# A change to a kernel

A Trainium2 kernel in raw Bass. Each change is traced through the code before it is run; then its result is given, and at the end why.

## The inputs

From the reference program:

~~~python
D_MODEL = 1024
BATCH = 1
SEQ = 256
DEPTH = 2
GRID_W = 64
N_MIXERS = 4
GROUP_WIDTH = D_MODEL // N_MIXERS
HEAD_DIM = 64
Q_BLOCK = 128
EPS = 1e-6
NA_HEADS = GROUP_WIDTH // HEAD_DIM
NA_WIN_ROWS = 8
NA_WIN_COLS = 16
DIFF_HEADS = GROUP_WIDTH // HEAD_DIM
DIFF_QK_DIM = HEAD_DIM // 2
DIFF_V_DIM = HEAD_DIM
GQA_HEADS = GROUP_WIDTH // HEAD_DIM
GQA_KV_HEADS = GQA_HEADS // 2
ROPE_THETA = 10000.0
MLA_HEADS = GROUP_WIDTH // HEAD_DIM
MLA_Q_LORA = GROUP_WIDTH
MLA_KV_LORA = GROUP_WIDTH // 2
MLA_NOPE_DIM = HEAD_DIM
MLA_ROPE_DIM = HEAD_DIM // 2
MLA_V_DIM = HEAD_DIM
D_FF = -(-8 * D_MODEL // (3 * 256)) * 256
IN_SIZES = (
    NA_HEADS * HEAD_DIM, NA_HEADS * HEAD_DIM, NA_HEADS * HEAD_DIM,
    DIFF_HEADS * 2 * DIFF_QK_DIM, DIFF_HEADS * 2 * DIFF_QK_DIM, DIFF_HEADS * DIFF_V_DIM,
    GQA_HEADS * HEAD_DIM, GQA_KV_HEADS * HEAD_DIM, GQA_KV_HEADS * HEAD_DIM,
    MLA_Q_LORA, MLA_KV_LORA, MLA_ROPE_DIM,
)
IN_WIDTH = sum(IN_SIZES)
DEPTH_2 = 4
def setup_inputs(seed=0):
    out = dict(first_inputs(seed))
    for name, value in second_inputs(seed + 1).items():
        if name != "x":
            out[name + "_2"] = value
    return out
def setup_inputs(seed=0):
    import zlib
    import numpy as np
    out = dict(_drawn_inputs(seed))
    spreads = {}
    factors = {'diff_lambda_q2': 3.659,
     'gqa_q_norm': 7.432,
     'gqa_k_norm': 7.125,
     'mla_q_norm': 6.372,
     'mla_kv_norm': 3.713,
     'ada_b_2': 2.767,
     'norm_gain_2': 3.075,
     'swa_sinks_2': 8.0,
     'gla_b_gate_2': 8.0,
     'gla_head_norm_2': 8.0}
    for name, (base, spread) in spreads.items():
        noise = np.random.default_rng([zlib.crc32(name.encode()), seed]).standard_normal(out[name].shape)
        drawn = base * np.exp(spread * noise) if base else spread * noise
        out[name] = __import__('jax').numpy.asarray(drawn.astype(out[name].dtype))
    for name, factor in factors.items():
        out[name] = (out[name] * factor).astype(out[name].dtype)
    return out
~~~

## The kernel

This version passes the check below. Parts that the changes do not touch are left out, as marked.

~~~python
import math
from contextlib import ExitStack
import numpy as np
import concourse.bass as bass
from concourse import mybir
P = 128
D = 1024
SEQ = 256
NT = SEQ // P
KT = D // P
HD = 64
DFF = 2816
NF = DFF // P
GRID = 64
DEPTH1, DEPTH2 = 2, 4
# ... lines 16 to 26 left out
SIZES1 = [{9: KT * 160}.get(u, UNIT) for u in W_IN1] + [UNIT] * (4 + FFN_UNITS)
IN2 = {"swa": [UNIT] * 6, "gla": [KT * 16] + [UNIT] * 12, "fox": [KT * 16] + [UNIT] * 12}
# ... lines 29 to 35 left out
ADA_LAYERS = 4
class Plan:
    def __init__(self, units, counts, begin, turns, lead, lo_at=None, pairs_to=-1):
        quarters = [(j, p, n) for j, n in enumerate(list(units) + [4] * 4) for p in range(n)]
        quarters[0:8] = [(int(up[0]), int(up[1]), 4) for up in lead.split()]
        assert sum(counts) == len(quarters)
        self.quarters, self.unit_end, at = {}, {}, 0
        for h, n in enumerate(counts):
            self.quarters[h] = [(j, p) for j, p, _ in quarters[at:at + n]]
            for i, (j, p, last) in enumerate(quarters[at:at + n]):
# ... lines 46 to 88 left out
NCOL2 = DEPTH2 * 16 + 1
WORK = 10560
def build(nc, wts, ada, ada_b, x_in, c_row, rel_bias, col1, row1, gain_mix, gain_ffn, col2, row2,
# ... lines 92 to 95 left out
    with ctx:
        def sb(name, shape, dt=f32):
            return ctx.enter_context(nc.sbuf_tensor(name, shape, dt))
        def sem(name):
            return ctx.enter_context(nc.semaphore(name))
# ... lines 101 to 108 left out
        hhi = sb("hhi", [P, KT, SEQ], f32r)
        hlo = sb("hlo", [P, KT, SEQ], f32r)
# ... lines 111 to 124 left out
        mod = sb("mod", [P, ADA_LAYERS, 48])
        acol = sb("acol", [P, 16])
# ... lines 127 to 153 left out
        psy = ctx.enter_context(nc.psum_tensor("psy", [P, 4, 512], f32))
        ps8 = psy[:].rearrange("p b (c n) -> p (b c) n", c=2)
# ... lines 156 to 162 left out
        hw = fold(w(1024, KT * SEQ), KT, SEQ)
# ... lines 164 to 185 left out
        ada_loaded = [sem(f"ada_loaded{i}") for i in range(2)]
        ada_used = [sem(f"ada_used{i}") for i in range(2)]
        ada_done = sem("ada_done")
        hi_done = sem("hi_done")
        lo_done = sem("lo_done")
        unit_mm = sem("unit_mm")
        bank_free = sem("bank_free")
        x_ready = sem("x_ready")
        std_ready = sem("std_ready")
        y_ready = sem("y_ready")
        xn_ready = sem("xn_ready")
        tr_done = sem("tr_done")
        hhi_done = sem("hhi_done")
        h_ready = sem("h_ready")
        ystd_ready = sem("ystd_ready")
        m_tr = sem("m_tr")
        m_hi = sem("m_hi")
        m_lo = sem("m_lo")
        pcol_loaded = sem("pcol_loaded")
        prow_loaded = sem("prow_loaded")
        ysq_ready = sem("ysq_ready")
        gain_loaded = sem("gain_loaded")
        bias_spread = sem("bias_spread")
        na_loaded = sem("na_loaded")
        silu_done = sem("silu_done")
        a_ready = sem("a_ready")
# ... lines 212 to 282 left out
        def last_unit(l, c):
            return isinstance(l, int) and l == DEPTH1 and c >= BASE2[DEPTH2 - 1] + (
                len(IN2[KINDS2[DEPTH2 - 1]]) + 4 + FFN_UNITS)
# ... lines 286 to 325 left out
        def _(sp):
# ... lines 327 to 348 left out
            for n in range(DEPTH2):
# ... lines 350 to 372 left out
        def _(pool):
# ... lines 374 to 377 left out
            for l in range(DEPTH1):
                if l > 0:
                    pool.wait_ge(h_ready, 16 * l)
                pool.dma_start(pcol[:, l], col1[l]).then_inc(pcol_loaded, 16)
                pool.dma_start(prow[:], row1[l].partition_broadcast(P)).then_inc(prow_loaded, 16)
                if l == 0:
                    pool.wait_ge(h_ready, 8)
# ... lines 385 to 387 left out
                    pool.dma_start(mod[:], ada_b).then_inc(pool_loads, 16)
# ... lines 389 to 409 left out
            for g4 in range(4):
# ... lines 411 to 414 left out
                nc.gpsimd.tensor_tensor(first, rows4[:, :, 0:P], own, ALU.add)
                nc.gpsimd.tensor_tensor(rows4[:, :, P:], rows4[:, :, P:], later, ALU.add).then_inc(fox_sum, 1)
                pool.wait_ge(fox_sum, g4 + 1)
                nc.gpsimd.tensor_tensor(rows4[:, :, 0:P], rows4[:, :, 0:P], later, ALU.add)
                nc.gpsimd.tensor_tensor(first, first, mask, ALU.add)
                nc.gpsimd.tensor_tensor(rows4[:, :, P:], rows4[:, :, P:], mask, ALU.add).then_inc(fox_tab, 1)
            pool.wait_ge(h_ready, 8 * (2 * (DEPTH1 + 2) + 2))
            pool.dma_start(nab[:, 0:D], final_gain[0].partition_broadcast(P)).then_inc(gain_loaded, 16)
        mm = nc.tensor.matmul
        def pe_unit_cols(pe, c, bank, n=2):
            k = part_of(c)
            width = n * P
            for cc in range(n):
                for kt in range(KT):
                    cols = slice(kt * width + cc * P, kt * width + cc * P + P)
                    for j, (a, h) in enumerate(((whi[:, k], hhi), (whi[:, k], hlo), (wlo[:, k], hhi))):
                        last = mm(psu[:, bank, cc * SEQ:(cc + 1) * SEQ], a[:, cols], h[:, kt, :],
                                  start=(kt == 0 and j == 0), stop=(kt == KT - 1 and j == 2))
            return last
        def pe_lead_cols(pe, l, c, banks, q):
            pe.wait_ge(lo_done, unit_no(l, c) + 1)
            for i, (u, kt) in enumerate([(0, 0), (0, 1), (1, 0), (0, 2), (0, 3), (1, 1), (0, 4), (0, 5), (1, 2), (0, 6), (0, 7)]
                                        + [(1, kt) for kt in range(3, KT)]):
                if i == 2:
                    pe.wait_ge(lo_done, unit_no(l, c + 1) + 1)
                if u == 0:
                    pe.wait_ge(h_ready, 8 * q + kt + 1)
                k = part_of(c + u)
                for cc in range(2):
                    cols = slice(kt * 256 + cc * P, kt * 256 + cc * P + P)
                    for j, (a, h) in enumerate(((whi[:, k], hhi), (whi[:, k], hlo), (wlo[:, k], hhi))):
                        last = mm(psu[:, banks[u], cc * SEQ:(cc + 1) * SEQ], a[:, cols], h[:, kt, :],
                                  start=(kt == 0 and cc == 0 and j == 0), stop=(kt == KT - 1 and j == 2), skip_group_check=True)
                if kt == KT - 1:
                    last.then_inc(unit_mm, 1)
        def pe_lead_quarter(pe, l, c, j, part, kind, q, width=256):
            if part == (2 if (l, c) == (0, 0) else 0):
                pe.wait_ge(lo_done, unit_no(l, c) + 1)
            if part == 0:
                if (l, c) == (0, 0):
                    pe.wait_ge(opening_lo, 1)
                if j == 1:
                    pe.wait_ge(h_ready if q < 2 * DEPTH1 else hhi_done, 8 * q + 4)
            k = part_of(c)
            for kt in (2 * part, 2 * part + 1):
                if j == 0:
                    pe.wait_ge(h_ready, 8 * q + max(kt + 1, 2))
                for half in range(2 if width > P else 1):
                    toks = slice(half * P, half * P + P)
                    cols = slice(kt * width + half * P, kt * width + min(half * P + P, width))
                    for p, (a, h) in enumerate(((whi[:, k], hhi), (whi[:, k], hlo), (wlo[:, k], hhi))):
                        start, stop = kt == 0 and half == 0 and p == 0, kt == KT - 1 and p == 2
# ... lines 467 to 474 left out
        def pe_cols_part(pe, c, cc, kts, o, width=256):
            k = part_of(c)
            for kt in kts:
                cols = slice(kt * width + cc * P, kt * width + min(cc * P + P, width))
                for j, (a, h) in enumerate(((whi[:, k], hhi), (whi[:, k], hlo), (wlo[:, k], hhi))):
                    last = mm(o, a[:, cols], h[:, kt, :], start=(kt == 0 and j == 0), stop=(kt == KT - 1 and j == 2))
            return last
        def pe_rows_part(pe, c, t, kts, width, o):
            k = part_of(c)
            toks = slice(t * P, t * P + P)
            for kt in kts:
                for j, (h, a) in enumerate(((hhi, whi[:, k]), (hlo, whi[:, k]), (hhi, wlo[:, k]))):
                    last = mm(o, h[:, kt, toks], a[:, kt * width:(kt + 1) * width],
                              start=(kt == 0 and j == 0), stop=(kt == KT - 1 and j == 2))
# ... lines 489 to 504 left out
        def pe_turn(pe, g, m, bank=1):
# ... lines 506 to 532 left out
        def act_turn(act, l, c, m, g, bank=1):
# ... lines 534 to 536 left out
            nc.scalar.copy(ahi[:, m % 4], psu[:, bank, 0:SEQ]).then_inc(m_hi, 1)
        def dve_turn(dve, m, g, bank=1):
            dve.wait_ge(m_hi, 8 * g + m + 1)
            nc.vector.tensor_tensor(alo[:, m % 4], psu[:, bank, 0:SEQ], ahi[:, m % 4].bitcast(f32), ALU.subtract).then_inc(m_lo, 1)
        def pe_norm(pe, m, q, idle=0, ahead=4):
            def turned(kt, t):
                return mm(ps8[:, kt, t * P:(t + 1) * P], x[:, t, kt * P:(kt + 1) * P], rows[:, t, 0:P],
                          start=True, stop=True)
            for _ in range(idle):
                mm(fold(psu[:, 1], 4, P), zeros[:], zeros[:].unsqueeze(1).to_broadcast([P, 4, P]), start=True, stop=True)
            pe.wait_ge(xn_ready, NT * m + 1)
            for kt in range(ahead):
                turned(kt, 0)
            pe.wait_ge(xn_ready, NT * m + 2)
            for kt in range(KT):
                turned(kt, 1).then_inc(tr_done, 1)
                if kt % 2 == 1:
                    for k in range(ahead + kt - 1, min(ahead + kt + 1, KT)):
                        turned(k, 0)
# ... lines 556 to 648 left out
        def act_copy(act, I0, items, plan, h):
            k = plan.transpose(h)
            if k is not None:
# ... lines 652 to 655 left out
                nc.scalar.copy(probT[:, k % 2, lo:], pso[:, lo:]).then_inc(pt_ready, 1)
        def act_exp(act, I0, items, plan, h):
            k = plan.score(h)
            if k is not None:
# ... lines 660 to 665 left out
                if it["sink"] is not None:
                    nc.scalar.activation(esink[:, k % 4], nmax[:, k % 4], ACT.Exp, bias=it["sink"])
                for t, span in enumerate(spans(it)):
                    last = nc.scalar.activation(prob[:, k % 2, span], src[:, span], ACT.Exp, bias=nmax[:, k % 4, t:t + 1],
                                                scale=1.0 if plain else -1.0,
                                                accum_out=psum_[:, k % 4, t:t + 1])
                last.then_inc(p_ready, 1)
        def dve_divide(dve, I0, it, k):
            dve.wait_ge(o_done, I0 + k + 1)
            if it["sink"] is not None:
                nc.vector.tensor_tensor(psum_[:, k % 4], psum_[:, k % 4], esink[:, k % 4], ALU.add)
# ... lines 677 to 679 left out
            if it["pair"] == 1:
                nc.vector.tensor_scalar(rsum[:, k % 4], rsum[:, k % 4], lamt[:, 4:5], None, ALU.mult)
# ... lines 682 to 684 left out
            last = nc.vector.tensor_tensor(dst, fold(psm[:, 0:P], NT, HD), rsum[:, k % 4].unsqueeze(2).to_broadcast([P, NT, HD]),
                                           ALU.mult)
            if it["pair"] == 1:
                nc.vector.drain()
                last = nc.vector.tensor_tensor(o, o, dst, ALU.subtract)
            last.then_inc(o_evac, 1)
        def dve_negated(dve, I0, it, k, src):
# ... lines 692 to 698 left out
            for t, span in enumerate(spans(it)):
                last = nc.vector.tensor_tensor_reduce(prob[:, k % 2, span], src[:, span], it["table"](t), -it["slope"],
                                                      it["nsink"] if it["nsink"] is not None else 3.0e38,
                                                      ALU.add, ALU.min, nmax[:, k % 4, t:t + 1])
# ... lines 703 to 720 left out
        def act_hi(act, l, c, i=0, first=False):
# ... lines 722 to 729 left out
            nc.scalar.copy(whi[:, part_of(c), 0:n], raw[:, slot_of(c), 0:n]).then_inc(hi_done, 1)
        def dve_lo(dve, l, c, i=0, quarters=(0, 4)):
            if last_unit(l, c + TURN * i if isinstance(i, int) else c):
                return
            n = size_of(l, c)
            cols = slice(n * quarters[0] // 4, n * quarters[1] // 4)
            dve.wait_ge(hi_done, unit_no(l, c, i) + 1)
            last = nc.vector.tensor_tensor(wlo[:, part_of(c), cols], raw[:, slot_of(c), cols],
                                           whi[:, part_of(c), cols].bitcast(f32), ALU.subtract)
            if quarters[1] == 4:
                last.then_inc(lo_done, 1)
        def act_logs():
            nc.scalar.preload_act_table_set("natural_log_exp_and_others")
        def act_table(func):
            nc.scalar.activation(spare[:], epsc[:], func)
        def act_mean(t, half, src, junk, sums, to):
            first = nc.scalar.activation(junk, src, ACT.Square, accum_out=sums)
            nc.scalar.drain()
            if half == 0:
# ... lines 749 to 755 stand in the diff
                if t == 0 and m <= 2 * DEPTH1:
                    if m == 0:
                        act.wait_ge(x_loaded[t], 16)
                    else:
                        act.wait_ge(x_ready, 4 * m + 2 * t + 2)
                    nc.scalar.activation(rows[:, t], x[:, t], ACT.Square, accum_out=ss[:, 2 * t:2 * t + 1])
                    nc.scalar.drain()
                    nc.scalar.activation(sd[:, t:t + 1], ss[:, 2 * t:2 * t + 1], ACT.Sqrt, bias=epsc[:], scale=1.0 / D).then_inc(std_ready, 1)
                    continue
                for half in range(2):
# ... lines 766 to 772 left out
        def act_norm1(act, q, gain, between=None):
            for ks in PAIRS:
                act.wait_ge(tr_done, 8 * q + ks[-1] + 1)
                for k in ks:
                    nc.scalar.activation(hhi[:, k], ps8[:, k], ACT.Identity, scale=gain[:, k:k + 1], bias=zcol[:]).then_inc(hhi_done, 1)
                if between is not None:
                    between(act, ks)
        def dve_split1(dve, q, l, gain, between=None):
            dve.wait_ge(pcol_loaded, 16 * (l + 1))
            for ks in PAIRS:
                dve.wait_ge(hhi_done, 8 * q + ks[-1] + 1)
                for k in ks:
                    nc.vector.scalar_tensor_tensor(out=hlo[:, k], in0=ps8[:, k], scalar=gain[:, k:k + 1], in1=hhi[:, k].bitcast(f32),
                                                   op0=ALU.mult, op1=ALU.subtract).then_inc(h_ready, 1)
# ... lines 787 to 810 stand in the diff
                nc.vector.tensor_tensor(wlo[:, 0, 1024:2048], raw[:, 0, 1024:2048], whi[:, 0, 1024:2048].bitcast(f32),
                                        ALU.subtract).then_inc(lo_done, 1)
            if ks == (2, 3):
                dve_lo(dve, 0, 1)
        def dve_scale(dve, m, t):
            dve.wait_ge(std_ready, NT * m + t + 1)
            nc.vector.reciprocal(rs[:, t:t + 1], sd[:, t:t + 1])
            nc.vector.drain()
            nc.vector.tensor_scalar(rows[:, t, 0:P], ident[:], rs[:, t:t + 1], None, ALU.mult).then_inc(xn_ready, 1)
        def dve_root_scales(dve, m, l, c):
            dve_scale(dve, m, 0)
            dve_lo(dve, l, c, quarters=(2, 3))
            dve_scale(dve, m, 1)
            dve_lo(dve, l, c, quarters=(3, 4))
# ... lines 825 to 837 left out
        def dve_post(dve, m, l, c):
            dve_lo(dve, l, c, quarters=(0, 2))
            dve.wait_ge(gain_loaded, 16 * (m + 1))
            def gained(b):
                cols = slice(b % 2 * 512, b % 2 * 512 + 512)
                dve.wait_ge(ysq_ready, 4 * m + b + 1)
                nc.vector.tensor_tensor(rows[:, b // 2, cols], psy[:, b], gain[:, cols], ALU.mult)
            def update(t):
# ... lines 846 to 848 left out
                for half in range(2):
                    cols = slice(half * 512, half * 512 + 512)
                    nc.vector.scalar_tensor_tensor(out=x[:, t, cols], in0=rows[:, t, cols], scalar=rs[:, 2 + t:3 + t],
                                                   in1=x[:, t, cols], op0=ALU.mult, op1=ALU.add).then_inc(x_ready, 1)
# ... lines 853 to 881 left out
        def dve_ada(dve, a, s, half):
            dve.wait_ge(ada_loaded[half], 16 * (a * STEPS + s + 1))
            for j in range(2):
                tile = ada_raw[:, half, j * D:(j + 1) * D]
                last = nc.vector.tensor_tensor_reduce(tile, tile, cvec[:], 1.0, 0.0, ALU.mult, ALU.add,
# ... lines 887 to 890 left out
            if isinstance(s, int) and isinstance(a, int):
                o = mod[:, a, 4 * s:4 * s + 4]
            else:
                o = mod[:].rearrange("p a c -> p (a c)")[:, bass.ds(a * 48 + 4 * s, 4)]
            nc.vector.drain()
            nc.vector.tensor_tensor(o, o, ada_part[:], ALU.add).then_inc(ada_done, 1)
        def dve_ffn(dve, l, c0, n, par, a):
            def activations(f, bank, aslot):
                dve.wait_ge(silu_done, n * NF + f + 1)
                nc.vector.tensor_tensor(a32[:, bank], sg[:, bank], psu[:, bank, SEQ:2 * SEQ], ALU.mult).then_inc(bank_free, 1)
# ... lines 901 to 903 left out
                nc.vector.tensor_tensor(alo[:, aslot], a32[:, bank], ahi[:, aslot].bitcast(f32), ALU.subtract).then_inc(a_ready, 1)
            for j in range(2):
                activations(j, par if j == 0 else 1 - par, j)
                dve_lo(dve, l, c0 + j + SPLIT)
                if a is not None:
                    dve_ada(dve, a, 1, j)
            def last_step(i, k, c):
# ... lines 911 to 913 left out
                dve_lo(dve, l, c + SPLIT, i)
# ... lines 915 to 918 left out
                dve_lo(dve, l, c + 1 + SPLIT, i)
            def turn(i):
                for k in range(2):
                    c = c0 + 2 + 3 * k
                    if k == 1 and isinstance(i, int):
                        last_step(i, k, c)
                        continue
                    for j in range(2):
                        dve_lo(dve, l, c + j + SPLIT, i)
# ... lines 928 to 930 left out
                    dve_lo(dve, l, c + 2 + SPLIT, i)
            turns(nc.vector, turn, True)
        def pe_gate(pe, n, which):
            if which == 0:
                pe.wait_ge(ada_done, STEPS * (n + 1))
            for j in range(KT):
                o = (pso if j < 4 else psm)[:, (j % 4) * P:(j % 4 + 1) * P]
                col = 16 + 24 * which + j
                last = mm(o, mod[:, n, col:col + 1].to_broadcast([P, P]), ident[:], start=True, stop=True)
            last.then_inc(gate_mm, 1)
        def act_gate(act, n, which):
            act.wait_ge(gate_mm, 2 * n + which + 1)
# ... lines 943 to 953 stand in the diff
                    nc.vector.tensor_tensor(x[:, t, cols], x[:, t, cols], rows[:, t, cols], ALU.add).then_inc(x_ready, 1)
        def dve_columns(dve, n, which):
            nc.vector.scalar_tensor_tensor(out=acol[:, 8 * which:8 * which + 8], in0=mod[:, n, 8 + 24 * which:16 + 24 * which],
                                           scalar=1.0, in1=pcol2[:, 16 * n + 8 * which:16 * n + 8 * which + 8],
                                           op0=ALU.add, op1=ALU.mult).then_inc(acol_ready, 1)
        def item(q, k, v, col, sink=None, nsink=None, pair=None, causal=False, pre=None, vpre=None, table=None, tpre=None, slope=1.0):
            return dict(q=q, k=k, v=v, col=col, sink=sink, nsink=nsink, pair=pair, causal=causal, pre=pre, vpre=vpre,
                        table=table, tpre=tpre, slope=slope)
        def na_table(h):
            return lambda t: fold(nab[:], NT, 4, SEQ)[:, t, h]
        def distance_table(t):
# ... lines 965 to 970 left out
        def heads1(l):
# ... lines 972 to 978 left out
            for h in range(4):
                for which in range(2):
                    p0, c = 64 * (h % 2) + 32 * which, (h // 2) * SEQ
                    ps = slice(p0, p0 + 32)
                    out.append(item(dfq[ps, c:c + SEQ], dfk[ps, c:c + SEQ],
                                    [dfv[:, kc * 256 + h * HD:kc * 256 + (h + 1) * HD] for kc in range(2)],
                                    h * HD, table=distance_table, slope=2.0 ** (-8.0 * (h + 1) / 4), pair=which,
# ... lines 986 to 997 left out
        def pe_mix1(pe, l):
            I0, b0, items = l * 20, l * 32, heads1(l)
            def small(t):
# ... lines 1001 to 1003 left out
                ks, toks = part_of(C1_SMALL), slice(t * P, t * P + P)
                for o, kts, base, width in (((psy[:, 2, 0:384] if t == 0 else psu[:, 1, 0:384]), (0, 1), 0, 384),
                                            ((psy[:, 3, :] if t == 0 else psm[:]), (2,), 768, 512)):
                    for kt in kts:
                        cols = slice(base + (kt % 2) * width, base + (kt % 2) * width + width)
                        for p, (h, a) in enumerate(((ahi, whi), (alo, whi), (ahi, wlo))):
                            last = mm(o, h[:, kt, toks], a[:, ks, cols],
# ... lines 1011 to 1030 left out
            for h in range(MIX.slots):
                for i, (j, part) in enumerate(MIX.quarters[h]):
# ... lines 1033 to 1066 left out
        def act_mix1(act, l):
            I0, items = l * 20, heads1(l)
            dst = {0: (naq, HD ** -0.5), 1: (nak, 1.0), 2: (nav, 1.0), 4: (dfk, 1.0), 5: (dfv, 1.0), 6: (gqr, 1.0), 8: (mcq, 1.0)}
            def evac(j):
                act.wait_ge(unit_mm, unit_no(l, j) + 1)
                if j == C1_SMALL:
                    for t in range(NT):
                        q, kv = (psy[:, 2, 0:384], psy[:, 3]) if t == 0 else (psu[:, 1, 0:384], psm[:])
                        nc.scalar.activation(qf[:, t * 384:(t + 1) * 384], q, ACT.Copy, scale=96 ** -0.5)
                        nc.scalar.copy(fold(kcat, NT, 4, 96)[:, t, :, 0:HD], fold(kv, 4, P)[:, :, 0:HD])
                        last = nc.scalar.copy(fold(mv, NT, 4, HD)[:, t], fold(kv, 4, P)[:, :, HD:P])
# ... lines 1078 to 1080 left out
                if u == 3:
                    for c in range(2):
                        last = nc.scalar.activation(dfq[:, c * SEQ:(c + 1) * SEQ], src[:, c * SEQ:(c + 1) * SEQ], ACT.Identity,
                                                    scale=dscale[:, c:c + 1], bias=zcol[:])
                    last.then_inc(bank_free, 1)
                elif u == 7:
                    nc.scalar.copy(fold(gkr, NT, P), fold(src, NT, 256)[:, :, 0:P])
                    nc.scalar.copy(fold(gv, NT, P), fold(src, NT, 256)[:, :, P:256]).then_inc(bank_free, 1)
                elif u == 9:
                    nc.scalar.copy(mckv, src[:, 0:320]).then_inc(bank_free, 1)
                else:
                    nc.scalar.activation(dst[u][0], src, ACT.Copy, scale=dst[u][1]).then_inc(bank_free, 1)
            for h in range(MIX.slots):
# ... lines 1094 to 1100 left out
                if h == 2:
# ... lines 1102 to 1107 left out
                    nc.scalar.activation(sd[:, 0:2], ss[:, 0:2], ACT.Sqrt, bias=epsc[:], scale=1.0 / 256)
                    nc.scalar.activation(sd[:, 2:4], ss[:, 2:4], ACT.Sqrt, bias=epsc[:], scale=1.0 / 128).then_inc(ml_std, 1)
                if h == 5:
                    act.wait_ge(ml_tr, l + 1)
                    for k in range(3):
# ... lines 1113 to 1115 left out
                        nc.scalar.activation(h32[:, k % 2], src, ACT.Identity, scale=pcol[:, l, 16 + k:17 + k], bias=zcol[:])
                        nc.scalar.drain()
                        nc.scalar.copy(ahi[:, k], h32[:, k % 2]).then_inc(ml_hi, 1)
                if h == 7:
                    act.wait_ge(gq_sum, l + 1)
                    nc.scalar.activation(gs[:, 1, 0:12], gs[:, 0, 0:12], ACT.Sqrt, bias=epsc[:], scale=1.0 / HD).then_inc(gq_std, 1)
# ... lines 1122 to 1127 left out
                if h == 11:
                    act.wait_ge(gq_tr, l + 1)
                    nc.scalar.activation(gqT, psu[:, 1], ACT.Copy, scale=HD ** -0.5)
                    nc.scalar.copy(gkT, psy[:, 3, 0:SEQ]).then_inc(gqa_ready, 1)
                if h in (17, 18, 19, 20):
                    act.wait_ge(ml_ctr, 4 * l + h - 16)
                    to, h0 = qcT if h < 19 else kcT, (h - 17) % 2 * 2
                    nc.scalar.copy(to[0:96, h0 * SEQ:(h0 + 2) * SEQ], psy[0:96, 3]).then_inc(ml_cev, 1)
                if h == 22:
                    act.wait_ge(sub_sum, l + 1)
                    nc.scalar.activation(gs[:, 1, 0:8], gs[:, 0, 0:8], ACT.Ln, bias=epsc[:], scale=1.0 / HD)
                    nc.scalar.drain()
                    nc.scalar.activation(gs[:, 2, 0:8], gs[:, 1, 0:8], ACT.Exp, scale=-0.5).then_inc(sub_std, 1)
# ... lines 1141 to 1146 left out
        def dve_mix1(dve, l):
            I0, items = l * 20, heads1(l)
            rc, rsn = tabs(*CB1["rope_c"], 256), tabs(*CB1["rope_s"], 256)
            def latent_norm():
# ... lines 1151 to 1153 left out
                for t in range(NT):
                    a, b = mcq[:, t * 256:(t + 1) * 256], mckv[:, t * 160:t * 160 + P]
                    nc.vector.tensor_scalar(a, a, rs[:, t:t + 1], None, ALU.mult)
                    last = nc.vector.tensor_scalar(b, b, rs[:, 2 + t:3 + t], None, ALU.mult)
                last.then_inc(ml_norm, 1)
            def head_sums():
# ... lines 1160 to 1162 left out
                qs, ks = scratch[:, 0:512], scratch[:, 1024:1280]
                nc.vector.tensor_tensor(qs, gqr, gqr, ALU.mult)
                nc.vector.tensor_tensor(ks, gkr, gkr, ALU.mult)
                nc.vector.tensor_tensor(scratch[:, 1536:1600], prow[:, 192:256], prow[:, 256:320], ALU.mult)
                nc.vector.drain()
                nc.vector.tensor_reduce(out=gs[:, 0, 0:8], in_=fold(qs, 8, HD), op=ALU.add, axis=AX.X)
                nc.vector.tensor_reduce(out=gs[:, 0, 8:12], in_=fold(ks, 4, HD), op=ALU.add, axis=AX.X)
                nc.vector.tensor_reduce(out=lamt[:, 0:2], in_=fold(scratch[:, 1536:1600], 2, 32), op=ALU.add,
                                        axis=AX.X).then_inc(gq_sum, 1)
            def head_norm():
# ... lines 1173 to 1175 left out
                for src, n, at in ((gqr, 8, 0), (gkr, 4, 8)):
                    v = fold(src, n, HD)
                    nc.vector.tensor_tensor(v, v, gs[:, 2, at:at + n].unsqueeze(2).to_broadcast([P, n, HD]), ALU.mult)
                nc.vector.drain()
                for src, n, gn in ((gqr, 8, "gq"), (gkr, 4, "gk")):
                    v = fold(src, n, HD)
                    nc.vector.tensor_tensor(v, v, prow[:, ROW1[gn][0]:ROW1[gn][1]].unsqueeze(1).to_broadcast([P, n, HD]), ALU.mult)
# ... lines 1183 to 1185 left out
            def head_rope():
# ... lines 1187 to 1189 left out
                nc.vector.tensor_tensor(lamt[:, 5:6], lamt[:, 2:3], lamt[:, 3:4], ALU.subtract)
                nc.vector.drain()
                nc.vector.tensor_tensor(lamt[:, 4:5], lamt[:, 5:6], prow[:, 320:321], ALU.add)
            def latent_rope():
# ... lines 1194 to 1198 left out
                nc.vector.tensor_tensor(u, qr, c4, ALU.mult)
                for i in range(2):
                    a, b = slice(16 * i, 16 * i + 16), slice(16 - 16 * i, 32 - 16 * i)
                    nc.vector.tensor_tensor(v[:, :, :, a], qr[:, :, :, b], s4[:, :, :, a], ALU.mult)
                kr = fold(mckv, NT, 160)[:, :, P:160]
                ku, kv_ = fold(kr_tmp[:, 0], NT, 32), fold(kr_tmp[:, 1], NT, 32)
                nc.vector.tensor_tensor(ku, kr, mc[:, :, 0:32], ALU.mult)
                for i in range(2):
                    a, b = slice(16 * i, 16 * i + 16), slice(16 - 16 * i, 32 - 16 * i)
                    nc.vector.tensor_tensor(kv_[:, :, a], kr[:, :, b], ms[:, :, a], ALU.mult)
                nc.vector.drain()
                nc.vector.tensor_tensor(qr, u, v, ALU.add)
                nc.vector.tensor_tensor(kr, ku, kv_, ALU.add)
# ... lines 1212 to 1217 left out
            def sub_sums():
                nc.vector.drain()
                nc.vector.tensor_tensor(fold(sq, NT, 256), dh, dh, ALU.mult)
                nc.vector.tensor_scalar(gain64, prow[:, 0:64], prow[:, 321:322], None, ALU.mult)
                nc.vector.drain()
                nc.vector.tensor_reduce(out=gs[:, 0, 0:8], in_=fold(sq, 8, HD), op=ALU.add, axis=AX.X).then_inc(sub_sum, 1)
            def sub_norm():
                dve.wait_ge(sub_std, l + 1)
                nc.vector.tensor_tensor(dh4, dh4, fold(gs[:, 2, 0:8], NT, 4).unsqueeze(3).to_broadcast([P, NT, 4, HD]), ALU.mult)
                nc.vector.drain()
                nc.vector.tensor_tensor(dh4, dh4, gain64.unsqueeze(1).unsqueeze(1).to_broadcast([P, NT, 4, HD]),
                                        ALU.mult).then_inc(mix_ready, 1)
            def neighbour_mask(head):
                dve.wait_ge(na_loaded, 16 * (l + 1))
                bias = fold(nab[:], NT, 4, 4, 64)[:, :, head]
                mask = cb[:, CB1["na"][0]:CB1["na"][1]].unsqueeze(1).unsqueeze(1).to_broadcast([P, NT, 4, 64])
                nc.vector.tensor_tensor(bias, bias, mask, ALU.add)
            for h in range(MIX.slots):
# ... lines 1236 to 1238 left out
                if h == 6:
                    for c in range(3):
                        dve.wait_ge(ml_hi, 3 * l + c + 1)
                        nc.vector.tensor_tensor(alo[:, c], h32[:, c % 2], ahi[:, c].bitcast(f32), ALU.subtract).then_inc(ml_h, 1)
# ... lines 1243 to 1256 left out
                if h in MIX.lo:
                    dve_lo(dve, l, MIX.lo[h] + SPLIT)
# ... lines 1259 to 1301 left out
        def rope(src, dst, c, s, u, v, d):
            def halves(ap):
                return ap.rearrange("p t (n two d) -> p t n two d", two=2, d=d)
            nc.vector.tensor_tensor(u, src, c, ALU.mult)
# ... lines 1306 to 1457 left out
        def act_swa(act, n, c0, b0):
# ... lines 1459 to 1461 left out
            def evac(j):
                act.wait_ge(unit_mm, unit_no(DEPTH1, c0 + j) + 1)
                src = psy[:, j % 2]
                if j == 2:
                    nc.scalar.copy(s_vv, src).then_inc(bank_free, 1)
                else:
# ... lines 1468 to 1470 left out
                    nc.scalar.activation(s_raw[:, r % 2], src, ACT.Copy, scale=1.0 if r == 0 else HD ** -0.5).then_inc(bank_free, 1)
            for h in range(SWA.slots):
# ... lines 1473 to 1479 left out
                if h in SWA_HEADS:
                    r = SWA_HEADS[h]
                    act.wait_ge(swa_tr, s5 + r + 1)
                    nc.scalar.copy(s_kT if r == 0 else s_qT[:, (r - 1) * 512:r * 512], psy[:, 3]).then_inc(swa_evac, 1)
# ... lines 1484 to 1489 left out
        def act_fox(act, n, c0, b0):
# ... lines 1491 to 1493 left out
            for h in range(FOX.slots):
# ... lines 1495 to 1497 left out
                if j is not None and 1 <= j < 13:
                    act.wait_ge(unit_mm, unit_no(DEPTH1, c0 + j) + 1)
                    grp, which = (j - 1) // 3, (j - 1) % 3
                    src = psy[:, j % 2]
                    if which == 0:
                        nc.scalar.activation(f_qT[:, grp * 512:(grp + 1) * 512], src, ACT.Copy, scale=HD ** -0.5).then_inc(bank_free, 1)
                    elif which == 1:
                        nc.scalar.copy(f_kT[:, grp * 512:(grp + 1) * 512], src).then_inc(bank_free, 1)
                    else:
                        dst = fold(f_v, NT, D)[:, :, grp * 256:(grp + 1) * 256]
                        nc.scalar.copy(dst, fold(src, NT, 256)).then_inc(bank_free, 1)
# ... lines 1509 to 1512 left out
                if h == 0:
# ... lines 1514 to 1516 left out
                    nc.scalar.activation(f_l, f_l, ACT.Exp, scale=-1.0)
                    nc.scalar.drain()
                    nc.scalar.activation(f_l, f_l, ACT.Ln, bias=1.0).then_inc(fox_l, 1)
                if h == 4:
                    act.wait_ge(fox_tr, 1)
                    nc.scalar.copy(lcq, psy[:, 2, 0:32]).then_inc(fox_ce, 1)
                if j is not None and j < 16:
                    act_hi(act, DEPTH1, c0 + j + SPLIT)
        def act_gla(act, n, c0, b0):
            g = DEPTH1 + n
            def evac(j):
                act.wait_ge(unit_mm, unit_no(DEPTH1, c0 + j) + 1)
                src, i = psy[:, j % 2], (j - 1) // 2
                if j == 0:
                    act.wait_ge(ones_row, 1)
                    last = nc.scalar.copy(g_low, psy[0:16, 0, 0:SEQ])
                elif j in (1, 3):
                    last = nc.scalar.activation(g_qT[:, i * 512:(i + 1) * 512], src, ACT.Copy, scale=P ** -0.5)
                elif j in (2, 4):
                    last = nc.scalar.copy(g_kT[:, i * 512:(i + 1) * 512], src)
                elif j < 9:
                    last = nc.scalar.copy(fold(g_v, NT, D)[:, :, (j - 5) * 256:(j - 4) * 256], fold(src, NT, 256))
                else:
                    dst = fold(g_ret, NT, D)[:, :, (j - 9) * 256:(j - 8) * 256]
                    if j < 11:
                        last = nc.scalar.copy(dst, fold(src, NT, 256))
# ... lines 1543 to 1549 left out
            for h in range(GLA.slots):
# ... lines 1551 to 1553 left out
                if h == 5:
# ... lines 1555 to 1558 left out
                    nc.scalar.activation(g_Q, g_Q, ACT.Exp, scale=-1.0)
                    nc.scalar.drain()
                    nc.scalar.activation(g_Q, g_Q, ACT.Ln, bias=1.0).then_inc(g_ln, 1)
                if h == 10:
                    act.wait_ge(g_cum, 1)
                    for t in range(NT):
                        dst = fold(g_bT, 4, SEQ)[:, :, t * P:(t + 1) * P]
                        last = nc.scalar.activation(dst, fold((pso, psm)[t][:], 4, P), ACT.Copy, scale=1.0 / 16)
# ... lines 1567 to 1575 left out
                if h == 25:
                    act.wait_ge(g_kt, 1)
                    nc.scalar.copy(fold(g_krow, 2, 512), psu[:]).then_inc(g_kr, 1)
# ... lines 1579 to 1584 left out
                if h in (43, 44):
# ... lines 1586 to 1593 left out
                    nc.scalar.activation(gs[:, 1, 4 * hp:4 * hp + 4], gs[:, 0, 4 * hp:4 * hp + 4], ACT.Sqrt, bias=epsc[:],
                                         scale=1.0 / 256).then_inc(g_std, 1)
# ... lines 1596 to 1601 left out
        def dve_swa(dve, n, c0, b0):
# ... lines 1603 to 1605 left out
            for h in range(SWA.slots):
# ... lines 1607 to 1615 left out
                if h in SWA.lo:
                    dve_lo(dve, DEPTH1, c0 + SWA.lo[h] + SPLIT)
                if h in (18, 22) and g < ADA_LAYERS:
                    dve_ada(dve, g, 0, (h - 18) // 4)
        def dve_fox(dve, n, c0, b0):
            I0, g = item0[n], DEPTH1 + n
            items = heads_fox(b0)
            for h in range(FOX.slots):
                dve_steps(dve, I0, items, FOX, h, g)
                if h == 0:
                    dve.wait_ge(unit_mm, unit_no(DEPTH1, c0) + 1)
                    nc.vector.tensor_scalar(f_x, psy[0:16, 0, 0:SEQ], pcol2[0:16, 16 * DEPTH2:16 * DEPTH2 + 1], None,
                                            ALU.add).then_inc(bank_free, 1)
                    dve.wait_ge(fox_l, 1)
                    nc.vector.scalar_tensor_tensor(out=f_lf, in0=f_x, scalar=0.0, in1=f_l, op0=ALU.min, op1=ALU.subtract)
                    nc.vector.drain()
                    for t in range(NT):
                        nc.vector.tensor_tensor_scan(f_c[:, t * P:(t + 1) * P], ones[0:16, :], f_lf[:, t * P:(t + 1) * P],
                                                     0.0 if t == 0 else f_c[:, P - 1:P], ALU.mult, ALU.add)
                        nc.vector.drain()
                    nc.vector.tensor_scalar(f_row, f_c, -1.0, None, ALU.mult).then_inc(fox_c, 1)
                if h in FOX.lo and FOX.lo[h] < 15:
                    dve_lo(dve, DEPTH1, c0 + FOX.lo[h] + SPLIT)
        def dve_gla(dve, n, c0, b0):
# ... lines 1640 to 1642 left out
            def exponents(lv):
# ... lines 1644 to 1646 left out
                nc.vector.tensor_tensor(fold(g_E[:, 0:512], 512 // m, m), b4[:, :, 1, :], ref, ALU.subtract)
                nc.vector.tensor_tensor(fold(g_E[:, 512:1024], 512 // m, m), ref, b4[:, :, 0, :], ALU.subtract).then_inc(g_e, 1)
            def operands(lv):
                m = 64 >> lv
                dve.wait_ge(g_x, lv)
                nc.vector.tensor_tensor(halves(g_Q, lv)[:, :, 1, :], halves(g_qT, lv)[:, :, 1, :], fold(g_E[:, 0:512], 512 // m, m), ALU.mult)
                nc.vector.tensor_tensor(halves(g_K, lv)[:, :, 0, :], halves(g_kT, lv)[:, :, 0, :], fold(g_E[:, 512:1024], 512 // m, m),
                                        ALU.mult).then_inc(g_qk, 1)
            def take_level(lv):
# ... lines 1656 to 1659 left out
                for t in range(NT):
                    dst, src = g_att[:, t * 512:(t + 1) * 512], psy[:, 2 + t]
                    if lv == 0:
                        last = nc.vector.tensor_tensor(fold(dst, 4, P), fold(src, 4, P), mask.unsqueeze(1).to_broadcast([P, 4, P]), ALU.mult)
# ... lines 1664 to 1668 left out
            def head_rows(hd):
                hp = hd // 2
                for t in range(NT):
                    at = 4 * hp + 2 * t + hd % 2
                    cols = slice(hd * 256, hd * 256 + 256)
                    last = nc.vector.scalar_tensor_tensor(out=rows[:, t, cols], in0=g_bank(t, hd)[:, hd % 2 * 256:hd % 2 * 256 + 256],
                                                          scalar=gs[:, 2, at:at + 1], in1=fold(g_ret, NT, D)[:, t, cols],
                                                          op0=ALU.mult, op1=ALU.mult)
                last.then_inc(g_row, 1)
            def head_gain(h0, n):
                r = fold(g_ret, NT, 4, 256)[:, :, h0:h0 + n]
                nc.vector.tensor_tensor(r, r, prow2[:, 32:288].unsqueeze(1).unsqueeze(1).to_broadcast([P, NT, n, 256]), ALU.mult)
# ... lines 1681 to 1684 left out
            for h in range(GLA.slots):
# ... lines 1686 to 1689 left out
                if h == 6:
                    dve.wait_ge(g_ln, 1)
                    for t in range(NT):
                        last = nc.vector.scalar_tensor_tensor(out=g_lag[:, t * 512:(t + 1) * 512], in0=psu[:, t, :], scalar=0.0,
                                                              in1=g_Q[:, t * 512:(t + 1) * 512], op0=ALU.min, op1=ALU.subtract)
                    last.then_inc(g_la, 1)
                    nc.vector.drain()
                if h == 11:
# ... lines 1698 to 1700 left out
                    nc.vector.tensor_tensor(fold(g_D, 16, 64), b3[:, :, 63:64].to_broadcast([P, 16, 64]), b3, ALU.subtract).then_inc(g_dec, 1)
                if h == 14:
                    dve.wait_ge(g_dex, 1)
                    dve.wait_ge(bank_free, b0 + 4)
                    nc.vector.tensor_tensor(g_lag, g_lag, g_qT, ALU.mult).then_inc(g_kd, 1)
# ... lines 1706 to 1710 left out
                if h == 18:
                    nc.vector.tensor_tensor(g_D, g_D, g_kT, ALU.mult).then_inc(g_kd, 1)
# ... lines 1713 to 1728 left out
                if h in (35, 37):
# ... lines 1730 to 1732 left out
                    for hd in range(4):
                        src = (psu[:, hd // 2] if c == 1 else (pso, psm)[hd // 2])[:, (hd % 2) * 256:(hd % 2 + 1) * 256]
                        cols = slice(hd * 256, hd * 256 + 256)
                        last = nc.vector.scalar_tensor_tensor(out=g_S[c][:, cols], in0=g_S[c - 1][:, cols],
                                                              scalar=gs[:, 2, hd * 4 + c:hd * 4 + c + 1], in1=src,
                                                              op0=ALU.mult, op1=ALU.add)
# ... lines 1739 to 1757 left out
                if h in GLA.lo and GLA.lo[h] < 15:
                    dve_lo(dve, DEPTH1, c0 + GLA.lo[h] + SPLIT)
        @block.tensor
        def _(pe):
            pe.wait_ge(ident_loaded, 16)
            pe.wait_ge(filled, 4)
            for l in range(DEPTH1):
                pe_norm(pe, 2 * l, 2 * l, 4 if l == 0 else 12, 2 if l == 0 else 4)
                pe_mix1(pe, l)
                pe_norm(pe, 2 * l + 1, 2 * l + 1, 14)
                pe_ffn(pe, l, C1_FFN, l, l * 32 + 10, 0)
            for n in range(DEPTH2):
# ... lines 1770 to 1779 stand in the diff
            act.wait_ge(filled, 4)
            act_table(ACT.Sqrt)
            act_sums(act, 0)
            act.wait_ge(opening_loaded, 16)
            nc.scalar.copy(whi[:, 0, 0:1024], raw[:, 0, 0:1024]).then_inc(opening_hi, 1)
            act.wait_ge(pcol_loaded, 16)
            act_norm1(act, 0, pcol[:, 0, 0:8], opening_split)
            act_hi(act, 0, 2, first=True)
            for l in range(DEPTH1):
                if l > 0:
# ... lines 1790 to 1800 left out
            for n in range(DEPTH2):
# ... lines 1802 to 1805 left out
                act_norm(act, 2 * g, acol[:, 0:8], mod[:, n, 0:8])
# ... lines 1807 to 1811 left out
                act_norm(act, 2 * g + 1, acol[:, 8:16], mod[:, n, 24:32])
# ... lines 1813 to 1815 left out
            act_sums(act, 2 * (DEPTH1 + DEPTH2))
        @block.vector
        def _(dve):
# ... lines 1819 to 1822 left out
            for t in range(NT):
                dve_scale(dve, 0, t)
            dve.wait_ge(opening_hi, 1)
            nc.vector.tensor_tensor(wlo[:, 0, 0:1024], raw[:, 0, 0:1024], whi[:, 0, 0:1024].bitcast(f32),
                                    ALU.subtract).then_inc(opening_lo, 1)
            dve_split1(dve, 0, 0, pcol[:, 0, 0:8], opening_rest)
            dve_lo(dve, 0, 2)
            for l in range(DEPTH1):
                if l > 0:
                    dve_root_scales(dve, 2 * l, l, 1)
                    dve_split1(dve, 2 * l, l, pcol[:, l, 0:8])
                    dve_lo(dve, l, 2)
                dve_mix1(dve, l)
                dve_post(dve, 2 * l, l, C1_FFN + 1)
                dve_root_scales(dve, 2 * l + 1, l, C1_FFN + 1)
                dve_split1(dve, 2 * l + 1, l, pcol[:, l, 8:16])
                dve_lo(dve, l, C1_FFN + 2)
                dve_ffn(dve, l, C1_FFN, l, 0, l)
                dve_post(dve, 2 * l + 1, l, PER1 + 1)
            nc.vector.tensor_scalar(nsink[:], prow2[:, 0:32], -1.0, None, ALU.mult)
            for n in range(DEPTH2):
                kind, c0, b0, g = KINDS2[n], BASE2[n], bank0[n], DEPTH1 + n
                nin = len(IN2[kind])
# ... lines 1846 to 1867 stand in the diff
            dve.wait_ge(gain_loaded, 16 * 5)
            for t in range(NT):
                dve.wait_ge(std_ready, NT * m + t + 1)
                nc.vector.reciprocal(rs[:, t:t + 1], sd[:, t:t + 1])
                nc.vector.drain()
                for half in range(2):
                    cols = slice(half * 512, half * 512 + 512)
                    nc.vector.scalar_tensor_tensor(out=rows[:, t, cols], in0=x[:, t, cols], scalar=rs[:, t:t + 1], in1=nab[:, cols],
                                                   op0=ALU.mult, op1=ALU.mult).then_inc(out_ready, 1)
def _unit(a):
    k, n = a.shape[0] // P, a.shape[1]
# ... lines 1879 to 1896 left out
def _weights(a):
# ... lines 1898 to 1911 left out
    for n, kind in enumerate(KINDS2):
# ... lines 1913 to 1923 left out
        else:
            columns = _column_units(win)
            units += [columns[12]] + [columns[4 * which + grp] for grp in range(4) for which in range(3)]
# ... lines 1927 to 1961 left out
def layout(a):
# ... lines 1963 to 1970 left out
    col2 = np.concatenate([_cols(a["norm_gain_2"][n, i]) for n in range(DEPTH2) for i in range(2)]
# ... lines 1972 to 1991 left out
~~~

## The check

Each version is built for the chip and then run in the instruction-level simulator with its race detector on. The run must end, and the outputs must be finite and agree with the reference within bounds. A version can fail by a data race, a semaphore race, a deadlock, NaN or inf, wrong values, a read of memory that it has not written, or a refusal by the build. The simulator fills memory that was never written with NaN and refuses most reads of bytes that still belong to an earlier tile.

## Change 1, to the kernel above

~~~diff
--- before.py
+++ after.py
@@ -749,7 +749,6 @@
                 nc.scalar.activation(mean[:, t:t + 1], sums, ACT.Identity, bias=epsc[:], scale=1.0 / D)
                 return first, None
             return first, nc.scalar.activation(to, sums, ACT.Sqrt, bias=mean[:, t:t + 1], scale=1.0 / D)
-        CHUNKS = ((0,), (1,), (2, 3), (4, 5), (6, 7))
         PAIRS = ((0, 1), (2, 3), (4, 5), (6, 7))
         def act_sums(act, m):
             for t in range(NT):
@@ -787,24 +786,39 @@
                 if between is not None:
                     between(dve, ks)
         def act_norm(act, q, scale, bias):
-            for ks in CHUNKS:
-                act.wait_ge(tr_done, 8 * q + ks[-1] // 2 * 2 + 2)
+            for ks in PAIRS:
+                act.wait_ge(tr_done, 8 * q + ks[-1] + 1)
+                direct = ks[0] % 4 == 0
                 for k in ks:
-                    nc.scalar.activation(hw[:, k], ps8[:, k], ACT.Identity, scale=scale[:, k:k + 1],
-                                         bias=bias[:, k:k + 1])
-                nc.scalar.drain()
-                nc.scalar.copy(hhi[:, ks[0]:ks[-1] + 1], hw[:, ks[0]:ks[-1] + 1]).then_inc(hhi_done, len(ks))
+                    last = nc.scalar.activation(hhi[:, k] if direct else hw[:, k], ps8[:, k], ACT.Identity, scale=scale[:, k:k + 1],
+                                                bias=bias[:, k:k + 1])
+                    if direct:
+                        last.then_inc(hhi_done, 1)
+                if not direct:
+                    nc.scalar.drain()
+                    nc.scalar.copy(hhi[:, ks[0]:ks[-1] + 1], hw[:, ks[0]:ks[-1] + 1]).then_inc(hhi_done, 2)
         def opening_split(act, ks):
             if ks == (0, 1):
                 act.wait_ge(raw_loaded[0], 16)
                 nc.scalar.copy(whi[:, 0, 1024:2048], raw[:, 0, 1024:2048]).then_inc(hi_done, 1)
             if ks == (2, 3):
                 act_hi(act, 0, 1, first=True)
-        def dve_split(dve, q):
-            for ks in CHUNKS:
-                dve.wait_ge(hhi_done, 8 * q + ks[-1] + 1)
+        def dve_split(dve, q, scale, bias, ahead=None):
+            for ks in PAIRS:
                 ks_ = slice(ks[0], ks[-1] + 1)
-                nc.vector.tensor_tensor(hlo[:, ks_], hw[:, ks_], hhi[:, ks_].bitcast(f32), ALU.subtract).then_inc(h_ready, len(ks))
+                if ks[0] % 4 == 0:
+                    dve.wait_ge(tr_done, 8 * q + ks[-1] + 1)
+                    for k in ks:
+                        nc.vector.tensor_scalar(hw[:, k], ps8[:, k], scale[:, k:k + 1], bias[:, k:k + 1], ALU.mult, ALU.add)
+                    nc.vector.drain()
+                    for k in ks:
+                        dve.wait_ge(hhi_done, 8 * q + k + 1)
+                        nc.vector.tensor_tensor(hlo[:, k], hw[:, k], hhi[:, k].bitcast(f32), ALU.subtract).then_inc(h_ready, 1)
+                else:
+                    if ks == (2, 3) and ahead is not None:
+                        dve_lo(dve, DEPTH1, ahead, quarters=(2, 4))
+                    dve.wait_ge(hhi_done, 8 * q + ks[-1] + 1)
+                    nc.vector.tensor_tensor(hlo[:, ks_], hw[:, ks_], hhi[:, ks_].bitcast(f32), ALU.subtract).then_inc(h_ready, 2)
         def opening_rest(dve, ks):
             if ks == (0, 1):
                 dve.wait_ge(hi_done, 1)
@@ -943,11 +957,13 @@
             act.wait_ge(x_ready, 4 + 4 * (2 * (DEPTH1 + n) + which))
             nc.scalar.copy(gain[:, 0:512], pso[:])
             nc.scalar.copy(gain[:, 512:1024], psm[:]).then_inc(gate_bcast, 1)
-        def dve_gated(dve, n, which, c):
+        def dve_gated(dve, n, which, c, m):
             dve.wait_ge(gate_bcast, 2 * n + which + 1)
             for t in range(NT):
                 for half in range(2):
                     cols = slice(half * 512, half * 512 + 512)
+                    if (t, half) == (1, 1) and m < 2 * (DEPTH1 + DEPTH2):
+                        dve_scale(dve, m, 0)
                     wait_y(dve, 2 * (DEPTH1 + n) + which, 2 * t + half, DEPTH1, c)
                     nc.vector.tensor_tensor(rows[:, t, cols], psy[:, 2 * t + half], gain[:, cols], ALU.mult)
                     nc.vector.drain()
@@ -1770,10 +1786,10 @@
                 kind, c0, b0, g = KINDS2[n], BASE2[n], bank0[n], DEPTH1 + n
                 nin = len(IN2[kind])
                 pe_gate(pe, n, 0)
-                pe_norm(pe, 2 * g, 2 * g, 6 if n == 0 else 0)
+                pe_norm(pe, 2 * g, 2 * g, 6 if n == 0 else 0, 4 if n == 0 else KT)
                 {"swa": pe_swa, "gla": pe_gla, "fox": pe_fox}[kind](pe, n, c0, b0)
                 pe_gate(pe, n, 1)
-                pe_norm(pe, 2 * g + 1, 2 * g + 1)
+                pe_norm(pe, 2 * g + 1, 2 * g + 1, 0, KT)
                 pe_ffn(pe, DEPTH1, c0 + nin + 4, g, b0 + nin, (b0 + nin) % 2)
         @block.scalar
         def _(act):
@@ -1846,22 +1862,21 @@
                 if n == 0:
                     dve_columns(dve, 0, 0)
                     dve_root_scales(dve, 2 * g, DEPTH1, 1)
-                dve_split(dve, 2 * g)
+                dve_split(dve, 2 * g, acol[:, 0:8], mod[:, n, 0:8], c0 + 1 if n > 0 else None)
                 dve_lo(dve, DEPTH1, c0 + 2)
                 dve.wait_ge(cb2_loaded, 16)
                 {"swa": dve_swa, "gla": dve_gla, "fox": dve_fox}[kind](dve, n, c0, b0)
                 for which, end, ahead in ((0, c0 + nin + 3, c0 + nin + 5), (1, c0 + nin + 4 + FFN_UNITS - 1, c0 + nin + 4 + FFN_UNITS + 1)):
                     m = 2 * g + which + 1
-                    dve_gated(dve, n, which, end)
+                    if m < 2 * (DEPTH1 + DEPTH2):
+                        dve_columns(dve, n + which, 1 - which)
+                    dve_gated(dve, n, which, end, m)
                     if m == 2 * (DEPTH1 + DEPTH2):
                         break
-                    dve_columns(dve, n + which, 1 - which)
-                    dve_scale(dve, m, 0)
-                    dve_lo(dve, DEPTH1, ahead, quarters=(0, 1))
+                    dve_lo(dve, DEPTH1, ahead, quarters=(0, 2))
                     dve_scale(dve, m, 1)
-                    dve_lo(dve, DEPTH1, ahead, quarters=(1, 4))
                     if which == 0:
-                        dve_split(dve, m)
+                        dve_split(dve, m, acol[:, 8:16], mod[:, n, 24:32], ahead)
                         dve_lo(dve, DEPTH1, c0 + nin + 6)
                         dve_ffn(dve, DEPTH1, c0 + nin + 4, g, (b0 + nin) % 2, g if g < ADA_LAYERS else None)
             m = 2 * (DEPTH1 + DEPTH2)
~~~

### Trace

Step 1. Hunks in order.
- `CHUNKS` is removed; `PAIRS` stays. The printed users of `CHUNKS` are `act_norm` and `dve_split`, both rewritten.
- `act_norm`: for pairs (0,1) and (4,5) it writes `hhi` directly from `ps8`. For (2,3) and (6,7) it goes through `hw`. It touches `tr_done` and `hhi_done`.
- `dve_split`: for direct pairs it now reads `ps8` (PSUM) and writes `hw` itself. It gains an optional `dve_lo` and touches `tr_done`, `hhi_done`, `h_ready`.
- `dve_gated`: takes `m`, and runs `dve_scale(dve, m, 0)` before chunk (1,1). It touches `sd`, `rs`, `rows[:, 0, 0:P]`, `std_ready`, `xn_ready`.
- Tensor queue: `pe_norm` gets `ahead=KT` except for the first norm of n = 0.
- Vector main loop: `dve_columns` moves before `dve_gated`; the `dve_lo` quarters are re-split.

Step 2. Semaphore counts in the new norm. Per norm, `act_norm` increments `hhi_done` by 1+1, 2, 1+1, 2, in total 8, as before. `dve_split` increments `h_ready` by 1+1, 2, 1+1, 2, in total 8. The wait `hhi_done` ≥ `8 * q + k + 1` for k = 0 gives 8q+1, which ACT's first direct activation supplies; k = 5 gives 8q+6, supplied after 2+2+2. The `tr_done` waits are 8q+2, 8q+4, 8q+6, 8q+8, and PE increments once per `turned(kt, 1)`. Every count is reachable.

Step 3. Quarters of `dve_lo` for `ahead`. Old: (0,1) and (1,4), the last incrementing `lo_done`. New: (0,2) in the loop, then (2,4) either in `dve_split(..., ahead)` for which = 0, or in the next layer's `dve_split(..., c0 + 1 if n > 0 ...)` for which = 1. For which = 1, `ahead` is `c0 + nin + 4 + FFN_UNITS + 1`, which is the next layer's c0 + 1 if `BASE2` steps by nin + 4 + `FFN_UNITS`; the printed `last_unit` uses that same sum. For n = 0, `dve_root_scales` completes (2,3) and (3,4), and `ahead` is None. The increment is issued once each.
Does delaying it starve PE? It comes at ks = (2,3), before any wait on PE's use of that unit, and needs only `hi_done`. No cycle appears in the printed lines.

Step 4. Operands. `nc.vector.tensor_scalar(hw[:, k], ps8[:, k], scale[:, k:k + 1], bias[:, k:k + 1], ...)` has one PSUM tensor input and two [P,1] scalars in `acol` and `mod`, whose values are used as fp32. The Trainium skill's PSUM page allows at most one PSUM tensor input, so this is legal. `acol` is written by `dve_columns` on the same engine; many instructions with drains lie between the two (each chunk of `dve_gated` drains), so the scalar is not stale. `mod[:, n]` has its final DVE writes in `dve_ada`, earlier on the same queue.

Step 5. Moved `dve_columns`. It writes `acol[:, 8*which..]`, which ACT reads in an earlier norm of the other parity. For n + which, half 1 − which: the half being rewritten was last read by the `act_norm` two norms earlier, and its `hhi_done` was already waited on by DVE. It closes.
As for `mod` readiness, the later `dve_ada` steps for a layer are on the same DVE queue ahead of it.

Step 6. ACT and DVE on one PSUM bank. `ps8` splits each of `psy`'s four banks in two, so k = 0,1 are bank 0 and k = 4,5 are bank 2. ACT waits `tr_done` ≥ 8q+2 and reads `ps8[:, 0]`; DVE waits the same value and reads `ps8[:, 0]`. Does anything order them? The `hhi_done` wait comes after DVE's `tensor_scalar` reads, behind the drain. So both engines read bank 0, all partitions, in the same window. The PSUM page states that any two different engines on one bank × quadrant collide, reads against reads included, and that colliding readers mostly get wrong data. By contrast `dve_split1` waits `hhi_done` for both halves of the bank before touching `ps8`, and the old `dve_split` never read PSUM. This is an unordered bank conflict, at q = 2g for n = 0 already. Whether the detector also counts reads against reads is not settled by the printed lines.

Step 7. Early `dve_scale(m, 0)`. It waits `std_ready` ≥ NT·m + 1. By the printed chunk order ACT's sums for t = 0 need x chunks (0,0) and (0,1), whose `x_ready` increments precede it; the body of the `act_sums` half loop is left out. `rows[:, 0, 0:P]` is no longer needed by DVE once x[:, 0] is updated, and the (1,1) chunk uses `rows[:, 1]`. No deadlock appears here.

Step 8. What does the early `xn_ready` release? PE in `pe_norm` waits `xn_ready` ≥ NT·m + 1, then runs `for kt in range(ahead): turned(kt, 0)`, with `ahead = KT` = 8. `turned(kt, 0)` writes `ps8[:, kt, 0:128]`: kt 0,1 go to bank 0, 2,3 to bank 1, 4,5 to bank 2, 6,7 to bank 3.
Meanwhile DVE, directly after the increment, runs chunk (1,1): `wait_y(..., 2 * t + half, ...)` with 3, then `nc.vector.tensor_tensor(rows[:, t, cols], psy[:, 2 * t + half], gain[:, cols], ALU.mult)`, which reads all of `psy[:, 3]`.
Take n = 0, which = 0, m = 2g+1. PE's call is `pe_norm(pe, 2 * g + 1, 2 * g + 1, 0, KT)`. Between y's last matmul and the transposes PE runs only `pe_gate`, which writes `pso` and `psm`. The next wait in `pe_norm`, NT·m + 2, is after all eight `turned(kt, 0)`.
Does something else make PE wait for DVE's bank 3 read? `pe_norm` is printed whole and contains only the two `xn_ready` waits; `pe_gate` for which = 1 has none. The increment that frees PE is issued before the read. Nothing orders them.

Step 9. Consequence. `turned(6, 0)` and `turned(7, 0)` overwrite columns 0–255 of bank 3, which still holds y for t = 1, columns 512–767, while DVE is about to read or is reading it. Before the change, `dve_scale(m, 0)` followed the whole of `dve_gated`, so bank 3 was read before `xn_ready` rose. With `ahead` 4 the early matmuls would stay in banks 0 and 1, which chunks (0,0) and (0,1) have finished. Bank 2 is also read already, in chunk (1,0). Only bank 3 is exposed, for every m of the second stack except the first and the final one.

Step 10. Weighing. Step 8 is a PE write against a DVE read of the same bytes, with no semaphore path on any schedule. Step 6 is a possible bank conflict of two readers and is met earlier in the run. Both are the same kind. Wrong values could follow, but the race detector would speak first. The forecast is a data race on `psy`.

Verdict before the run: it fails with a data race (chance of passing: 5 in 100).

### Result

The version failed with a data race.

~~~text
PsumBankConflict: PSUM bank conflict (core 0): Activation READ(psy) and the earlier DVE READ(psy) both use PSUM bank 4, partitions 0-31, and nothing orders them: the earlier instruction is DVE instruction #874 and engine Activation is only synchronized with DVE instructions through #871.
Prior Instruction I-14331 : DVE TensorScalarPtr out=[dt.float32@work_set+1280:[[10560, 128], [1, 256]]] in=[dt.float32@psy_set+256:[[2048, 128], [1, 256]], dt.float32@acol_set+1:[[16, 128], [1, 1]], dt.float32@mod_set+1:[[192, 128], [1, 1]]] op0=AluOpType.mult reverse0=False op1=AluOpType.add reverse1=False apply_transpose=False is_tensor_scalar_addr=False is_scalar_tensor_tensor=False is_tensor_tensor_scan=False negate_second_output=False 
Current Instruction I-11699 : ACT Activation wait:S[tr_done]>=34 out=[dt.float32r@hhi_set:[[2048, 128], [1, 256]]] in=[dt.float32@psy_set:[[2048, 128], [1, 256]], dt.float32@mod_set:[[192, 128], [1, 1]], dt.float32@acol_set:[[16, 128], [1, 1]], 0] func=ActivationFunctionType.Identity  update:S[hhi_done]++1
~~~

## Trying a fix

Step 6 found this fault: ACT's wait `tr_done`>=34 is 8·4+2, pair (0, 1) at q=4, and the earlier DVE `tensor_scalar` reads k=1 at psy_set+256 in the same bank. A repair must order ACT's bank reads before DVE's. Step 8's early release of bank 3 needs mending too.

~~~diff
--- before.py
+++ after.py
@@ -808,5 +808,5 @@
                 ks_ = slice(ks[0], ks[-1] + 1)
                 if ks[0] % 4 == 0:
-                    dve.wait_ge(tr_done, 8 * q + ks[-1] + 1)
+                    dve.wait_ge(hhi_done, 8 * q + ks[-1] + 1)
                     for k in ks:
                         nc.vector.tensor_scalar(hw[:, k], ps8[:, k], scale[:, k:k + 1], bias[:, k:k + 1], ALU.mult, ALU.add)
@@ -963,9 +963,9 @@
                 for half in range(2):
                     cols = slice(half * 512, half * 512 + 512)
-                    if (t, half) == (1, 1) and m < 2 * (DEPTH1 + DEPTH2):
-                        dve_scale(dve, m, 0)
                     wait_y(dve, 2 * (DEPTH1 + n) + which, 2 * t + half, DEPTH1, c)
                     nc.vector.tensor_tensor(rows[:, t, cols], psy[:, 2 * t + half], gain[:, cols], ALU.mult)
                     nc.vector.drain()
+                    if (t, half) == (1, 1) and m < 2 * (DEPTH1 + DEPTH2):
+                        dve_scale(dve, m, 0)
                     nc.vector.tensor_tensor(x[:, t, cols], x[:, t, cols], rows[:, t, cols], ALU.add).then_inc(x_ready, 1)
         def dve_columns(dve, n, which):
~~~

`hhi_done` at 8q+2 and 8q+6 follows both ACT reads of banks 0 and 2, so DVE reads after them, and ACT needs nothing back from DVE inside the norm. With `dve_scale` after the drained multiply, `xn_ready` also covers the bank 3 read. The counts stay the same. The remaining risks are the left-out body of `act_sums`, which must need only t = 0 chunks, and a hidden user of the moved quarters or of `hw`. Chance of passing: 84 in 100.

The patched version passed the check.

The pass confirms that ordering DVE's reads behind ACT's removes the reported conflict; it does not show that the move of `dve_scale`, never run alone, was needed. The text before the run put it too strictly in saying that a repair must order ACT's bank reads before DVE's: the rule asks only that the two be ordered, and DVE's reads first, or reads by ACT alone, would satisfy it too. The patched version was not run on a chip. The patch cures the fault. It gives up the overlap of both engines' reads within banks 0 and 2, and makes the per-k `hhi_done` waits redundant. Both `ahead=KT` and the direct writes of `hhi` stay. The forecast guessed at the left-out body of `act_sums`.

## Why change 1 failed

The deciding rule, from the PSUM page and the message, is that two engines on one bank and quadrant must be ordered, reads against reads included. In the passing kernel `act_norm` alone read `ps8` in these norms and `dve_split` read only `hw` and `hhi`, both in SBUF; `dve_split1` reads `ps8` after `hhi_done`.

The PSUM page measures ScalarE-read with VectorE-read collisions as an error with mostly wrong data, so on a chip the run would report an error and likely compute with wrong values if the reads overlap (not run).

The trace in hindsight. The forecast was right. Step 6 found the reported pair; step 10 leaned on step 8, a second race on psy that the message does not name (not run alone). The patched version closes it by order: `ahead` stays `KT`, but `xn_ready` for t = 0 now rises only after DVE's drained read of bank 3. Step 9 misplaces the columns: `ps8` gives each k 256 columns, so `turned(6, 0)` writes columns 0–127 of bank 3 and `turned(7, 0)` columns 256–383, which hold y's columns 512–639 and 768–895; the overlap with DVE's read of the whole bank stands.

Step 4 errs for the first norm of n = 0: "each chunk of `dve_gated` drains" does not apply there. `dve_columns(dve, 0, 0)` is followed by `dve_root_scales`, whose two `dve_scale` calls drain; the conclusion stands.

Step 6's doubt whether reads count against reads is settled: they do. Step 7 rested partly on the left-out half loop of `act_sums`.

To carry over. When a change lets a second engine read a PSUM bank that one engine used to evacuate, look for a semaphore path, direct or through another engine, between the two engines' accesses wherever they share a bank and a quadrant; a shared wait on the producer does not order them.
